# A change to a kernel

A Trainium2 kernel in Tile. Each change is traced through the code before it is run; then its result is given, and at the end why.

## The inputs

From the reference program:

~~~python
D_MODEL = 1024
BATCH = 1
SEQ = 1024
DEPTH = 2
D_RWKV = D_MODEL // 2
RWKV_HEAD = 64
RWKV_HEADS = D_RWKV // RWKV_HEAD
D_CONV = D_MODEL - D_RWKV
CONV_WIDTH = 3
LORA_W = 64
LORA_A = 64
LORA_G = 128
D_IN_A = 3 * D_RWKV + LORA_W + LORA_A + LORA_G
D_IN_B = 3 * D_CONV
D_IN = D_IN_A + D_IN_B
GN_EPS = 64e-5
SSM_GROUP = 16
SSM_GROUPS = D_MODEL // SSM_GROUP
SSM_STATE = 64
SSM_CHUNK = 128
D_FF = 4 * D_MODEL
D_PLE = 256
RMS_EPS = 1e-6
kernel_name = 'hybrid_rwkv7_shortconv_s5_block'
~~~

The reference program's inputs, by name, type and shape:

~~~text
x: float32 [1, 1024, 1024]
p: float32 [2, 1, 1024, 256]
l0_norm_mix: float32 [1024]
l0_w_in: float32 [1024, 3328]
l0_shift_mu: float32 [1792]
l0_w0: float32 [512]
l0_w_lora_up: float32 [64, 512]
l0_a0: float32 [512]
l0_a_lora_up: float32 [64, 512]
l0_g_lora_up: float32 [128, 512]
l0_k_k: float32 [512]
l0_k_a: float32 [512]
l0_r_k: float32 [8, 64]
l0_ln_w: float32 [512]
l0_ln_b: float32 [512]
l0_conv_w: float32 [3, 512]
l0_w_out: float32 [1024, 1024]
l0_norm_ffn: float32 [1024]
l0_ffn_up: float32 [1024, 4096]
l0_ffn_down: float32 [4096, 1024]
l0_norm_ple: float32 [1024]
l0_ple_gate: float32 [1024, 1024]
l0_ple_proj: float32 [256, 1024]
l1_norm_mix: float32 [1024]
l1_lambda_re: float32 [64, 64]
l1_lambda_im: float32 [64, 64]
l1_log_step: float32 [64]
l1_b_re: float32 [64, 64, 16]
l1_b_im: float32 [64, 64, 16]
l1_c_re: float32 [64, 16, 64]
l1_c_im: float32 [64, 16, 64]
l1_d_skip: float32 [1024]
l1_glu_w1: float32 [1024, 1024]
l1_glu_w2: float32 [1024, 1024]
l1_norm_ffn: float32 [1024]
l1_ffn_up: float32 [1024, 4096]
l1_ffn_down: float32 [4096, 1024]
l1_norm_ple: float32 [1024]
l1_ple_gate: float32 [1024, 1024]
l1_ple_proj: float32 [256, 1024]
norm_final: float32 [1024]
~~~

## The kernel

This version passes the check below. Parts that the changes do not touch are left out, as marked.

~~~python
import math
import concourse.bass as bass
from concourse import mybir
from concourse.masks import make_identity
F32 = mybir.dt.float32
F32R = mybir.dt.float32r
AF = mybir.ActivationFunctionType
ALU = mybir.AluOpType
PSUM = bass.MemoryType.PSUM
DRAM = bass.MemoryType.DRAM
P = 128
T = 1024
D = 1024
ND = D // P
H = 512
EPS = 1e-6
NG = 2
S5_AT, S5_EACH, S5_FFN = 74, 8, 30
S5_STEPS = (0, 7, 8, 9, 10, 12, 13, 16, 18, 19), (9, 11, 13, 15, 17, 20)
FFN_UP = (1, 1, 1, 2, 3, 0, 0, 0)
FFN_U = (1, 1, 4)
FFN_D = (0, 0, 3, 7)
# ... lines 23 to 31 stand in the diff
        self.pools = pools
    def tile(self, *a, tag, **k):
        return self.pools[tag].tile(*a, tag=tag, **k)
class Turns:
    def __init__(self, *pools):
        self.pools, self.n = pools, 0
    def tile(self, *a, tag, **k):
        pool, tag = self.pools[self.n % len(self.pools)]
        self.n += 1
        return pool.tile(*a, tag=tag, **k)
class Trunk:
    def __init__(self, tc, ins, out):
        self.tc, self.nc, self.i, self.out = tc, tc.nc, ins, out
    def setup(self, cp):
        nc, i = self.nc, self.i
        self.cp = cp
        self.ident = cp.tile([P, P], F32, name="ident")
        make_identity(nc, self.ident)
# ... lines 50 to 55 left out
    def setup2(self):
        nc, i, cp = self.nc, self.i, self.cp
        self.columns(("l0_shift_mu", "l0_w0", "l0_a0", "l0_k_k", "l0_k_a", "l0_r_k", "l0_ln_w", "l0_ln_b", "l0_conv_w",
                      "l0_norm_ffn", "l0_norm_ple", "l1_norm_mix", "l1_norm_ffn", "l1_norm_ple", "norm_final"), nc.scalar)
        self.cst = self.mp.tile([P, 448], F32, name="cst")
        nc.scalar.dma_start(self.cst, i["consts"][:, 0:448])
        signs = cp.tile([P, 2], F32, name="signs")
        nc.scalar.dma_start(signs, i["consts"][:, 448:450])
        self.msc = self.cst[:, 0:128]
        self.lmask = self.cst[:, 128:320]
# ... lines 66 to 71 stand in the diff
        self.glu0 = mp.tile([P, 512], F32, name="glu0")
        nc.scalar.dma_start(self.glu0, i["l0_g_lora_up"])
        self.reset = mp.tile([P, 512], F32, name="reset")
        nc.gpsimd.memset(self.reset, 1.0)
        nc.gpsimd.memset(self.reset.rearrange("p (c t) -> p c t", t=64)[:, :, 0:1], 0.0)
        self.carry = mp.tile([P, 16], F32, name="carry")
        nc.gpsimd.memset(self.carry, 0.0)
        self.ucarry = mp.tile([P, 8], F32, name="ucarry")
        nc.gpsimd.memset(self.ucarry, 0.0)
        self.gneps = mp.tile([P, 1], F32, name="gneps")
        nc.vector.memset(self.gneps, 64e-5)
        self.oneka = mp.tile([P, 4], F32, name="oneka")
        nc.vector.tensor_scalar(self.oneka, self.c("l0_k_a", 0, 4), -0.5, 1.0, ALU.mult, ALU.add)
        self.halfka = mp.tile([P, 4], F32, name="halfka")
        nc.vector.tensor_scalar(self.halfka, self.c("l0_k_a", 0, 4), 0.5, 0.0, ALU.mult, ALU.add)
        self.halfb = mp.tile([P, 8], F32, name="halfb")
        for n, t in enumerate(("l0_w0", "l0_a0")):
            nc.vector.tensor_scalar(self.halfb[:, 4 * n:4 * n + 4], self.c(t, 0, 4), 0.5, 0.0, ALU.mult, ALU.add)
    def columns(self, names, q):
# ... lines 91 to 104 left out
        ps = self.pc.tile([P, H], F32, tag="a", name="ps_cv")
        nc.tensor.transpose(ps[:, :P], rows, self.ident)
# ... lines 107 to 109 left out
    def c(self, name, j, n=1):
        t, k = self.col[name]
        return t[:, k + j:k + j + n]
    def wload(self, ap, kt, cols, pool=None):
        nc = self.nc
        n = kt * cols
        raw = self.wp.tile([P, 1024], F32, tag="wraw", name="wraw")
        nc.sync.dma_start(raw[:, :n].rearrange("p (k c) -> p k c", k=kt), ap)
        hi = (pool or self.wp).tile([P, 1024], F32R, tag="whi", name="whi")
        lo = (pool or self.wp).tile([P, 1024], F32R, tag="wlo", name="wlo")
        nc.scalar.copy(hi[:, :n], raw[:, :n])
# ... lines 121 to 128 left out
        nc.tensor.matmul(ps, wh, xh, start=start, stop=False)
        nc.tensor.matmul(ps, wh, xl, start=False, stop=False)
        nc.tensor.matmul(ps, wl, xh, start=False, stop=stop)
    def pair(self, pool, shape, tag, bufs=None):
        return tuple(pool.tile(shape, F32R, tag=tag + x, name=tag + x, bufs=bufs) for x in "hl")
    def prep(self, gain, split=True, eng=None, known={}, late=False):
        st = {"xn": [{}, {}], "n": [0, 0], "acc": [None, None], "rstd": [known.get(0), known.get(1)]}
        def done(j, hf):
            nc = self.nc
            s = self.hv(j, hf)
            if split:
                xn = self.pair(self.prp, [P, H], "pr")
                nc.scalar.activation(xn[0], s, AF.Copy, scale=self.c(gain, j))
                nc.vector.scalar_tensor_tensor(xn[1], s, self.c(gain, j), xn[0].bitcast(F32), ALU.mult, ALU.subtract)
# ... lines 143 to 145 left out
            st["acc"][hf] = self.sumsq(s, st["acc"][hf], eng=eng)
            st["n"][hf] += 1
            if st["n"][hf] == ND and not late:
                st["rstd"][hf] = self.rstd(st["acc"][hf])
# ... lines 150 to 152 left out
    def sumsq(self, s, acc, bufs=(2, 4), eng=None):
        nc = self.nc
        if acc is None:
            acc = self.np_.tile([P, H], F32, tag="acc", name="acc", bufs=bufs[0])
            nc.scalar.activation(acc, s, AF.Square)
        else:
            sq = self.np_.tile([P, H], F32, tag="sq", name="sq", bufs=bufs[1])
            nc.scalar.activation(sq, s, AF.Square)
            (eng or nc.vector).tensor_add(acc, acc, sq)
        return acc
    def rstd(self, *args):
        r = self.rstd_steps(*args)
        next(r)
        return next(r)[0]
    def rstd_steps(self, *accs, pool=None, tag="m"):
        nc = self.nc
        pool = pool or self.pm
        cols = [slice(t * P, (t + 1) * P) for t in range(4)]
        n = len(accs)
        ps = pool.tile([P, H], F32, tag=tag, name="ps_ms")
        for m, acc in enumerate(accs):
            for t, c in enumerate(cols):
                nc.tensor.matmul(ps[:, 4 * m + t:4 * m + t + 1], acc[:, c], self.meanw[:, 0:1], start=True, stop=True)
        sd = self.cp.tile([P, 8], F32, tag="sd8", name="sd8")
        nc.scalar.activation(sd[:, :4 * n], ps[:, :4 * n], AF.Sqrt, bias=self.eps)
        q = self.cp.tile([P, 8], F32, tag="rs8", name="rs8")
        nc.vector.reciprocal(q[:, :4 * n], sd[:, :4 * n])
        yield
        out = []
        for m in range(n):
            ps = pool.tile([P, H], F32, tag=tag, name="ps_rs")
            for t, c in enumerate(cols):
                nc.tensor.matmul(ps[:, c], q[:, 4 * m + t:4 * m + t + 1].broadcast_to([P, P]), self.ident, start=True, stop=True)
            r = self.np_.tile([P, H], F32, tag="rstd", name="rstd")
            nc.scalar.copy(r, ps)
            out.append(r)
        yield out
    def ffn(self, l, xn, rstd, done, hook):
        nc = self.nc
        V, G, A = nc.vector, nc.gpsimd, nc.scalar
# ... lines 193 to 224 left out
            dw[d] = tuple(self.wp.tile([P, 8, P], F32R, tag=t, name=t) for t in ("whi", "wlo"))
# ... lines 226 to 228 left out
        def u_run(k):
# ... lines 230 to 235 left out
            first = (1, 0) if m < 4 else (0, 1)
# ... lines 237 to 239 left out
                    st[hf, "ps"] = pool.tile([P, H], F32, tag=tag, name="ps_up")
# ... lines 241 to 275 left out
        def d_run(d):
# ... lines 277 to 279 left out
            X, Y, Z = (self.pq.tile([P, H], F32, tag="d", name="ps_dn" + x) for x in "xyz")
# ... lines 281 to 292 left out
        def d_plain(d, wh, wl):
            st, jp = sts[d // 4], d % 4
            for hf in range(2):
                for m in range(2):
                    ps = self.pq.tile([P, H], F32, tag="d", name="ps_dn")
                    for kk in range(2):
                        x = st[2 * kk + hf]
                        self.mm3(ps, wh[:, 2 * kk + m], wl[:, 2 * kk + m], x[0], x[1], kk == 0, kk == 1)
                        if kk == 0:
# ... lines 302 to 316 left out
        for k in range(-6, ND_ + 3):
            d = d_run(k) if 0 <= k < ND_ else iter(())
            u = u_run(k) if k >= -5 else iter(())
            for s in range(8):
                if s < 7:
                    next(d, 0)
                for _ in range(FFN_UP[s]):
                    next(u, 0)
                for f in due.pop(8 * k + s, ()):
                    f()
            for q in d, u:
                next(q, 0)
        assert not due
    def load_p(self, l, hf):
        nc = self.nc
        pt = self.pair(self.pp, [P, 2, H], "pT")
# ... lines 333 to 335 left out
        for f in range(2):
            ps = self.pm.tile([P, H], F32, tag="m", name="ps_pt")
            for t in range(4):
                nc.tensor.transpose(ps[:, t * P:(t + 1) * P], raw[:, t, f * P:(f + 1) * P], self.ident)
            nc.scalar.copy(pt[0][:, f], ps)
            nc.vector.tensor_sub(pt[1][:, f], ps, pt[0][:, f].bitcast(F32))
        return pt
    def ple(self, l, xn, rstd, pt, done, side):
        nc = self.nc
        gate, proj = self.i[f"l{l}_ple_gate"], self.i[f"l{l}_ple_proj"]
        wp = None
        per = -(-len(side) // 13)
        for j0 in range(0, ND, 2):
# ... lines 349 to 353 left out
            for ks in ((range(6), range(6, 8)) if j0 == 0 else (range(8),)):
                for n, hf in ((0, 0), (0, 1), (1, 0), (1, 1)):
                    j = js[n]
                    if ks[0] == 0:
                        ps[j, hf] = self.pd.tile([P, H], F32, tag="d", name="ps_g")
# ... lines 359 to 364 left out
                    for k in range(2):
                        self.mm3(pp, wp[0][:, k, cs], wp[1][:, k, cs], pt[hf][0][:, k], pt[hf][1][:, k], k == 0, k == 1)
                    g = self.ep.tile([P, H], F32, tag="e", name="g_ple")
                    nc.vector.tensor_mul(g, ps[j, hf], rstd[hf])
# ... lines 369 to 373 left out
                    for _ in range(per):
                        if side:
                            next(side.pop(0), 0)
    def m0_x(self, hf, j, st):
# ... lines 378 to 381 left out
        ps = self.pc.tile([P, H], F32, tag="b", name="ps_xt") if hf == 0 else self.pd.tile([P, H], F32, tag="d", name="ps_xt")
        for t in range(4):
            nc.tensor.transpose(ps[:, t * P:(t + 1) * P], raw[:, t], self.ident)
        if hf == 0:
            xt = self.hp.tile([P, H], F32, name="h", tag=f"hm{j}")
            self.hm.append(xt)
            nc.vector.tensor_copy(xt, ps)
            self.x_split(xt, j, st)
        else:
            xt = self.ep.tile([P, H], F32, tag="ec", name="xt", bufs=4)
            nc.scalar.copy(xt, ps)
            nc.sync.dma_start(self.hscr[j], xt)
        st["acc"] = self.sumsq(xt, st.get("acc"), (1, 1), nc.gpsimd)
        yield
    def x_split(self, xt, j, st):
        nc = self.nc
        pr = self.pair(self.prp, [P, H], "pr")
        nc.scalar.activation(pr[0], xt, AF.Copy, scale=self.c("l0_norm_mix", j))
        nc.vector.scalar_tensor_tensor(pr[1], xt, self.c("l0_norm_mix", j), pr[0].bitcast(F32), ALU.mult, ALU.subtract)
        st.setdefault("xn", []).append(pr)
# ... lines 402 to 406 left out
            self.x_split(xt, j, st)
    def zmm(self, st, col, out):
        w = self.wload(self.i["l0_w_in"][:, col:col + P].rearrange("(k p) c -> p k c", p=P), 8, P)
        yield
        xn = st["xn"]
        ps = self.pd.tile([P, H], F32, tag="d", name="ps_z")
        for k in range(8):
# ... lines 414 to 421 stand in the diff
        ps = []
        yield from self.zmm(st, n * P, ps)
        z = self.zp.tile([P, H + 1], F32, tag="z", name="z")
        nc.vector.tensor_mul(z[:, 1:], ps[0], st["rstd"])
        nc.gpsimd.tensor_copy(z[:, 0:1], self.carry[:, n:n + 1])
        nc.gpsimd.tensor_copy(self.carry[:, n:n + 1], z[:, H:H + 1])
        d = self.ep.tile([P, H], F32, tag="ez", name="zd", bufs=2)
        nc.gpsimd.tensor_sub(d, z[:, :H], z[:, 1:])
        o = pool.tile([P, H], F32, tag=tag, name=tag, bufs=bufs)
        nc.vector.scalar_tensor_tensor(o, d, self.c("l0_shift_mu", n), z[:, 1:], ALU.mult, ALU.add)
# ... lines 432 to 434 left out
        if tag == "sg":
            nc.scalar.activation(o, o, AF.Tanh, scale=0.5)
            nc.gpsimd.tensor_scalar(o, o, 0.5, 0.5, ALU.mult, ALU.add)
        yield
    def z(self, st, p):
        out = st.setdefault(p, {})
        return [self.zshift(st, p + 4 * n, self.rkp, t, out, b) for n, t, b in ((1, "k", 1), (0, "r", 1), (2, "v", 2))]
    def lora(self, st):
        return [self.zshift(st, 12, self.rp, "tw", st), self.zshift(st, 13, self.rp, "sg", st, 2)]
    def conv(self, st, j, out):
# ... lines 445 to 448 left out
        def c1():
            ps = []
            yield from self.zmm(st, base + 512 + j * P, ps)
            s["zc"] = e("zc")
            nc.vector.tensor_mul(s["zc"], ps[0], st["rstd"])
            yield
        def c2():
            ps = []
            yield from self.zmm(st, base + 1024 + j * P, ps)
            zx = e("zx")
            nc.vector.tensor_mul(zx, ps[0], st["rstd"])
# ... lines 460 to 464 left out
            nc.scalar.activation(o, u[:, 2:], AF.Copy, scale=self.c("l0_conv_w", j))
            nc.vector.scalar_tensor_tensor(o, u[:, 1:H + 1], self.c("l0_conv_w", 4 + j), o, ALU.mult, ALU.add)
            nc.vector.scalar_tensor_tensor(o, u[:, 0:H], self.c("l0_conv_w", 8 + j), o, ALU.mult, ALU.add)
            nc.gpsimd.tensor_mul(o, o, st["rstd"])
            yield
        def c3():
            ps = []
            yield from self.zmm(st, base + j * P, ps)
            o = s["o"]
            nc.vector.tensor_mul(o, o, ps[0])
            out[4 + j] = self.split(o, self.rp, "yb", 2)
# ... lines 476 to 493 left out
    def rwkv_f(self, st, p, cx):
# ... lines 495 to 498 left out
        kk = cx["kk"] = e("kk")
        nc.scalar.activation(kk, k, AF.Copy, scale=self.c("l0_k_k", p))
        sq = e("kksq")
        nc.scalar.activation(sq, kk, AF.Square)
        ps = self.pc.tile([P, H], F32, tag="a", name="ps_w")
        nc.tensor.matmul(ps, self.lwa[0:64, fs], tw[0:64], start=True, stop=True)
        sw = e("sw")
        nc.scalar.activation(sw, ps, AF.Tanh, bias=self.halfb[:, p:p + 1], scale=0.5)
        nc.gpsimd.tensor_scalar(sw, sw, 0.5, 0.5, ALU.mult, ALU.add)
        L = cx["L"] = e("L")
        nc.vector.tensor_tensor_scan(L, self.reset, sw, 0.0, ALU.mult, ALU.add)
        ps = self.pc.tile([P, H], F32, tag="a", name="ps_a")
        nc.tensor.matmul(ps, self.lwa[64:128, fs], tw[64:128], start=True, stop=True)
        at = cx["at"] = e("at")
        nc.scalar.activation(at, ps, AF.Tanh, bias=self.halfb[:, 4 + p:5 + p], scale=0.5)
        v8 = lambda t: t.rearrange("p (c t) -> p c t", t=64)
        eL = cx["eL"] = self.rp.tile([P, 8, 65], F32, tag="eL", name="eL", bufs=1)
        nc.gpsimd.memset(eL[:, :, 0:1], 1.0)
        nc.scalar.activation(eL[:, :, 1:65], v8(L), AF.Exp, scale=-CLOG)
        nc.scalar.activation(L, L, AF.Exp, scale=CLOG)
        DC = cx["DC"] = self.rp.tile([P, 8], F32, tag="DC", name="DC", bufs=3)
        nc.gpsimd.tensor_copy(DC.rearrange("p (c o) -> p c o", o=1), eL[:, :, 64:65])
        yield
        ps = self.pc.tile([P, H], F32, tag="a", name="ps_ss")
        for t in range(4):
            nc.tensor.matmul(ps[:, 2 * t:2 * t + 2], sq[:, t * P:(t + 1) * P], self.bd[:, 0:P:64], start=True, stop=True)
        rn = self.rp.tile([P, 8], F32, tag="g1", name="rn", bufs=2)
        nc.vector.tensor_scalar_max(rn, ps[:, 0:8], 1e-24)
# ... lines 527 to 533 stand in the diff
            nc.tensor.transpose(ps[:, t * P:(t + 1) * P], sq[:, t * P:(t + 1) * P], self.ident)
        nc.vector.tensor_mul(kk, kk, ps)
        yield
    def rwkv_a(self, st, p, cx):
        nc = self.nc
        r, k, v = (st[p][t] for t in "rkv")
        cx["v"], cx["sg"] = v, st["sg"]
        kk, enL, at, eL = cx["kk"], cx["L"], cx["at"], cx["eL"]
        e = lambda n: self.ep.tile([P, H], F32, tag="ea", name=n, bufs=5)
# ... lines 543 to 647 stand in the diff
        fs = slice(p * P, (p + 1) * P)
        Yv = Y
        s1 = self.rp.tile([P, 8], F32, tag="g1", name="g1", bufs=2)
        nc.vector.tensor_reduce(s1, Yv, mybir.AxisListType.X, ALU.add)
        nc.vector.tensor_scalar_mul(s1, s1, 1.0 / 64)
        bc = lambda t: t.rearrange("p (u o) -> p u o", o=1).broadcast_to([P, 8, 64])
        yield
        nc.vector.tensor_sub(Yv, Yv, bc(s1))
        sq = self.ep.tile([P, H], F32, tag="eb", name="gsq", bufs=1)
        nc.scalar.activation(sq, Y.rearrange("p c i -> p (c i)"), AF.Square)
        s2 = self.rp.tile([P, 8], F32, tag="g2", name="g2", bufs=2)
        yield
        nc.vector.tensor_reduce(s2, sq.rearrange("p (u i) -> p u i", i=64), mybir.AxisListType.X, ALU.add)
        nc.scalar.activation(s2, s2, AF.Sqrt, bias=self.gneps, scale=1.0 / 64)
# ... lines 662 to 669 stand in the diff
        y2 = sq
        for h in range(2):
            for c in range(2):
                nc.scalar.copy(y2.rearrange("p (c t) -> p c t", t=64)[64 * h:64 * h + 64, c:8:2],
# ... lines 674 to 679 stand in the diff
        out[p] = self.split(y2, self.rp, "ya", 2)
        yield
    def split(self, t, pool=None, tag="pr", bufs=None):
        nc = self.nc
        pr = self.pair(pool or self.prp, [P, H], tag, bufs)
        nc.scalar.copy(pr[0], t)
        nc.vector.tensor_sub(pr[1], t, pr[0].bitcast(F32))
        return pr
    def inverse(self, SB, cx):
        nc = self.nc
        quads = [slice(32 * q, 32 * q + 32) for q in range(4)]
        nt = lambda q, c, cb: SB[quads[q], c, 64 + 32 * cb:96 + 32 * cb]
        c8 = lambda n: self.rp.tile([P, 8, 32], F32, tag="inv", name=n, bufs=4)
        fl = lambda t: t.rearrange("p c t -> p (c t)")
        lm = lambda i, s=slice(0, P): self.lmask[s, 32 * i:32 * i + 32].rearrange("p (o t) -> p o t", o=1).broadcast_to([s.stop - s.start, 8, 32])
        pv = lambda ps: ps[:, :256].rearrange("p (c t) -> p c t", c=8)
        R = c8("R")
        for q, s in enumerate(quads):
            nc.vector.tensor_mul(R[s], SB[s, :, 64 + 32 * (q % 2):96 + 32 * (q % 2)], lm(0, s))
        nc.vector.tensor_add(R, R, lm(5))
        Tm = c8("Tm")
        nc.vector.transpose(fl(Tm), fl(R))
        yield
        for lv in range(1, 5):
            px = pv(self.pc.tile([P, H], F32, tag="a", name="ps_ix"))
            for c in range(8):
                for q, s in enumerate(quads):
                    nc.tensor.matmul(px[s, c], nt(q, c, q % 2), Tm[s, c], start=True, stop=True)
            X = c8("X")
            nc.vector.tensor_mul(X, px, lm(lv))
            yield
            pt = pv(self.pc.tile([P, H], F32, tag="a", name="ps_it"))
            for c in range(8):
                for s in quads:
                    nc.tensor.matmul(pt[s, c], R[s, c], X[s, c], start=True, stop=True)
            T2 = c8("T2")
            nc.vector.tensor_add(T2, Tm, pt)
            R = c8("R2")
            nc.vector.transpose(fl(R), fl(T2))
            Tm = T2
            yield
        px = pv(self.pc.tile([P, H], F32, tag="a", name="ps_fx"))
        X = c8("X21")
        for c in range(8):
            for b in (0, 2):
                nc.tensor.matmul(px[quads[b + 1], c], nt(b, c, 1), Tm[quads[b], c], start=True, stop=True)
        for b in (0, 2):
            nc.vector.tensor_copy(X[quads[b + 1]], px[quads[b + 1]])
        yield
        pt = pv(self.pc.tile([P, H], F32, tag="a", name="ps_ft2"))
        Rf = self.rp.tile([P, 8, 64], F32, tag="Rf", name="Rf", bufs=2)
        for c in range(8):
            for b in (0, 2):
                nc.tensor.matmul(pt[quads[b], c], X[quads[b + 1], c], R[quads[b + 1], c], start=True, stop=True)
        for b in (0, 2):
            q0, q1 = quads[b], quads[b + 1]
            nc.gpsimd.memset(Rf[q1, :, 0:32], 0.0)
            nc.gpsimd.tensor_copy(Rf[q1, :, 32:64], R[q1])
            nc.gpsimd.tensor_copy(Rf[q0, :, 0:32], R[q0])
            nc.scalar.copy(Rf[q0, :, 32:64], pt[q0])
        cx["Rf"] = Rf
        yield
    def s5_tables(self, pool, sp, keep_p):
        nc, i = self.nc, self.i
        V = nc.vector
# ... lines 745 to 749 left out
        def add(a, b):
# ... lines 751 to 753 left out
        def aff(a, m, c):
            o = t(); V.tensor_scalar(o, a, float(m), float(c), ALU.mult, ALU.add); return o
# ... lines 756 to 762 left out
        def doub(E):
            return mul(E, aff(E, 1.0, 2.0))
# ... lines 765 to 767 left out
        def lam(nm):
# ... lines 769 to 772 left out
            nc.tensor.transpose(ps[:, 0:64], raw, self.ident[0:64, 0:64])
# ... lines 774 to 779 left out
        nc.sync.dma_start(ls, i["l1_log_step"].rearrange("(o g) -> o g", o=1).broadcast_to([P, 64]))
        x = t("lsc")
        V.tensor_scalar(x, ls, -100.0, 1.0 / 128, ALU.max, ALU.mult)
        E = em1(x)
        for _ in range(4):
            E = doub(E)
        E = aff(E, 1.0, 1.0)
        for _ in range(3):
            E = mul(E, E)
        step = keep(E, "step")
        x = mul(lre, step)
        x2 = t("x2")
        V.tensor_scalar(x2, x, -80.0, 1.0 / 128, ALU.max, ALU.mult)
        E = em1(x2)
        for _ in range(7):
            E = doub(E)
# ... lines 796 to 824 left out
        inv = t("inv")
        V.reciprocal(inv, den)
        inv = keep(inv, "invl")
# ... lines 828 to 840 left out
        for _ in range(3):
# ... lines 842 to 848 left out
        ps = self.pm.tile([P, H], F32, tag="m", name="ps_lam")
        nc.tensor.transpose(ps[:, 0:64], raw, self.ident[0:64, 0:64])
        eye = pool.tile([P, 16], F32, name="eye")
# ... lines 852 to 863 left out
    def s5_piece(self, pc, pool):
# ... lines 865 to 867 left out
        G = nc.gpsimd
        V = nc.vector
# ... lines 870 to 884 left out
        ps = self.pm.tile([P, H], F32, tag="m", name="ps_c")
# ... lines 886 to 888 left out
        X = pool.tile([P, 2, NG, 16], F32, tag="cx", name="cx", bufs=2)
        V.tensor_scalar_mul(X.rearrange("p n g c -> p (n g c)"), ps[:, 0:32 * NG], self.nsgn)
        X = [X[:, 0], X[:, 1]]
# ... lines 892 to 902 left out
        W = self.s5w[pc]
# ... lines 904 to 920 left out
        ps = self.pm.tile([P, H], F32, tag="m", name="ps_bl")
# ... lines 922 to 927 left out
        ps = self.pm.tile([P, H], F32, tag="m", name="ps_k")
# ... lines 929 to 934 left out
        R = 64 * 240
# ... lines 936 to 940 left out
    def s5_phases(self, pc, pool):
        nc = self.nc
        G = nc.gpsimd
        E = pool.tile([P, 2, P], F32, tag="s5p", name="phase", bufs=1)
# ... lines 945 to 958 left out
    def s5_u(self, j, rstd, pool):
# ... lines 960 to 965 left out
        Z = pool.tile([P, 8, 8, 16], F32, tag="Z", name="Z", bufs=1)
# ... lines 967 to 972 left out
        Y = pool.tile([P, 8, 8, 16], F32, tag="Y", name="Y", bufs=2)
        return {"Z": Z, "Y": Y}
    def s5_t(self, i, cj, q, pool):
# ... lines 976 to 981 left out
        R = 64 * 240
        nc.sync.dma_start(toep, self.toep[256:256 + P * R].rearrange("(p g c) -> p g c", p=P, g=64)[:, 4 * i:4 * i + 4, 0:P])
        ps = self.pm.tile([P, H], F32, tag="m", name="ps_u2")
        for g in range(4):
            nc.tensor.transpose(ps[:, g * P:(g + 1) * P], cj["Z"][:, 4 * b + g].rearrange("p s c -> p (s c)"), self.ident)
        U = q["U"] = pool.tile([P, 4, P], F32, tag="U", name="U", bufs=3)
        nc.scalar.copy(U, ps.rearrange("p (g c) -> p g c", g=4))
        rc = q["rc"] = pool.tile([P, 2, 2, P], F32, tag="rc", name="rc", bufs=2)
        for n in range(2):
            nc.scalar.activation(rc[:, :, n], self.later.rearrange("p (o c) -> p o c", o=1).broadcast_to([P, 2, P]), AF.Copy,
                                 scale=self.rho[:, 2 * i + n:2 * i + n + 1])
    def s5_x(self, i, q, pool):
        nc = self.nc
        V, G = nc.vector, nc.gpsimd
        w, U = q["w"], q["U"]
        v = lambda t: t.rearrange("p (r n c) -> p r n c", r=2, n=2)
        px = self.pd.tile([P, H], F32, tag="d", name="ps_x")
# ... lines 999 to 1019 left out
    def s5_y(self, i, cj, q):
# ... lines 1021 to 1023 left out
        py = [self.pd.tile([P, H], F32, tag="d", name="ps_y") for g in range(NG)]
        for n in range(2):
            for g in range(NG):
                nc.tensor.matmul(py[g][:, n * P:(n + 1) * P], q["U"][:, NG * n + g], toep[:, NG * n + g], start=n == 0, stop=False,
                                 skip_group_check=True)
        for n in range(2):
            for r in range(2):
                for g in range(NG):
                    rows = slice(64 * g, 64 * g + 64)
                    nc.tensor.matmul(py[g][:, n * P:(n + 1) * P], h[rows, r, n], w[rows, n, (NG + r) * P:(NG + r + 1) * P],
                                     start=False, stop=r == 1, skip_group_check=True)
        for g in range(NG):
            nc.scalar.copy(cj["Y"][:, :, 4 * b + g:4 * b + 4:2].rearrange("p t n c -> p n t c"),
                           py[g][:, 0:2 * P].rearrange("p (n t c) -> p n t c", n=2, t=8))
    def s5_out(self, cj, pool):
        nc = self.nc
        Y = cj["Y"]
        y = pool.tile([P, T], F32, tag="y", name="y", bufs=1)
        ys = y.rearrange("p (c s) -> p s c", s=8)
        for b in range(2):
            ps = self.pm.tile([P, H], F32, tag="m", name="ps_y1")
            for t in range(4):
                nc.tensor.transpose(ps[:, t * P:(t + 1) * P], Y[:, 4 * b + t].rearrange("p g c -> p (g c)"), self.ident)
            nc.scalar.activation(ys[:, 4 * b:4 * b + 4], ps.rearrange("p (t c) -> p t c", t=4), AF.Gelu_apprx_tanh)
        return [self.split(y[:, hf * H:(hf + 1) * H]) for hf in range(2)]
    def s5(self, st, done):
        nc, tc = self.nc, self.tc
        with tc.tile_pool(name="s5u", bufs=1, reuse_waits="tile") as pool, tc.manual_schedule(engines={mybir.EngineType.PE}):
            N = 2 * ND
# ... lines 1053 to 1059 left out
            for s in range(-2, N + 2):
                if 0 <= s - 2 < N:
                    self.s5_y(s - 2, cj[(s - 2) // 2], q.pop(s - 2))
                if 0 <= s < N:
                    self.s5_x(s, q[s], pool)
                if 0 <= s + 1 < N:
                    self.s5_t(s + 1, cj[(s + 1) // 2], q.setdefault(s + 1, {}), pool)
                if s - 2 >= 0 and s % 2 == 1:
                    v.append(self.s5_out(cj.pop((s - 2) // 2), pool))
                if s % 2 == 0 and s // 2 + 1 < ND:
                    cj[s // 2 + 1] = self.s5_u(s // 2 + 1, st["rstd"], pool)
        with tc.tile_pool(name="glu", bufs=3, reuse_waits="tile") as ep:
            for j in range(ND):
# ... lines 1073 to 1075 left out
                for hf in range(2):
                    pp = []
                    for w in (w2, w1):
# ... lines 1079 to 1081 left out
                        pp.append(ps)
# ... lines 1083 to 1088 left out
    def turn(self, hf, jj, t, scale):
        nc = self.nc
        ps = self.pm.tile([P, H], F32, tag="m", name="ps_ft")
        for q in range(4):
            nc.tensor.transpose(ps[:, q * P:(q + 1) * P], self.hv(jj * 4 + q, hf)[:, t * P:(t + 1) * P], self.ident)
        o = self.xp.tile([P, H], F32, tag="ot%d" % jj, name="ot", bufs=(8, 3)[jj])
        nc.vector.scalar_tensor_tensor(o, ps, scale, self.gbc[:, jj * H:(jj + 1) * H], ALU.mult, ALU.mult)
        return o
    def finish(self):
        nc = self.nc
        self.gbc = self.xp.tile([P, D], F32, name="gbc", bufs=1)
        nc.sync.dma_start(self.gbc, self.i["norm_final"].rearrange("(o d) -> o d", o=1).broadcast_to([P, D]))
        ot = {}
        n, acc = [0, 0], [None, None]
        def done(j, hf):
            acc[hf] = self.sumsq(self.hv(j, hf), acc[hf])
# ... lines 1105 to 1111 left out
            for t in range(4):
                nc.tensor.matmul(ps[:, t:t + 1], acc[hf][:, t * P:(t + 1) * P], self.meanw[:, 0:1], start=True, stop=True)
# ... lines 1114 to 1117 left out
            for t in range(4):
                rows = self.out[0, hf * H + t * P:hf * H + (t + 1) * P, :]
                o = ot[hf, t]
                nc.scalar.activation(o, o, AF.Copy, scale=rs[:, t:t + 1])
                nc.sync.dma_start(rows[:, 0:H], o)
                nc.sync.dma_start(rows[:, H:D], self.turn(hf, 1, t, rs[:, t:t + 1]))
        return done
    def mixer0(self, hp, cp):
        tc, nc = self.tc, self.nc
        i = self.i
        from contextlib import ExitStack
        with ExitStack() as st:
# ... lines 1130 to 1138 stand in the diff
            self.np_ = E(tc.tile_pool(name="np0", bufs=2, reuse_waits="tile"))
            self.rkp = E(tc.tile_pool(name="rk", bufs=5, reuse_waits="tile"))
            self.hp, self.hm = hp, []
            self.mp = mp
            self.setup(cp)
            self.state = [None] * 4
            with tc.manual_schedule(engines={mybir.EngineType.PE}):
# ... lines 1146 to 1148 left out
    def mixer0_run(self):
        nc, hp = self.nc, self.hp
        def go(crit, jobs, units):
            jobs = list(jobs)
# ... lines 1153 to 1157 left out
            def unit():
                while cur[1] < len(jobs):
                    if cur[0] != cur[1]:
                        cur[0] = cur[1]
                        for q in (cur[1], cur[1] + 1):
                            if q < len(jobs) and q not in begun:
                                begun.add(q)
                                next(jobs[q], None)
                    try:
                        next(jobs[cur[1]])
# ... lines 1168 to 1173 left out
            while crit or later:
                crit += [c[0] for c in later if step >= c[2]]
                later = [c for c in later if step < c[2]]
                for c in list(crit):
                    if next(c, self) is self:
# ... lines 1179 to 1184 left out
        def swap():
            yield
            for j in range(ND):
                nc.gpsimd.dma_start(self.hscr2[j], self.hm[j])
            self.hm = []
            for j in range(ND):
                t = hp.tile([P, H], F32, name="h", tag=f"hm{j}")
                nc.gpsimd.dma_start(t, self.hscr[j])
                self.hm.append(t)
        def scale0():
            yield
            acc = None
            for j in range(ND):
                t = self.ep.tile([P, H], F32, tag="ec", name="hq", bufs=4)
                nc.sync.dma_start(t, self.hscr2[j])
                yield
                acc = self.sumsq(t, acc, (1, 1), nc.gpsimd)
            for _ in range(12):
                yield
            r = self.rstd_steps(acc, pool=self.pc, tag="a")
            next(r)
# ... lines 1206 to 1214 stand in the diff
        a = lambda n: (self.rwkv_a(st(n), n % 4, cx[n]), NA)
        c = lambda n: (self.rwkv_c(n % 4, cx[n]), NCH)
        g = lambda n: (self.rwkv_g(n % 4, cx[n], ya if n < 4 else yb), NG_)
        C = lambda n: self.conv(st(4 * (n // 4)), n % 4, ya if n < 4 else yb)
        z = lambda n: self.z(st(n), n % 4)
        W = lambda ks, y: self.w_out(ks, y)
        X = lambda hf, s: [self.m0_x(hf, j, s) for j in range(ND)]
        def mix(a, b, n):
            a, b = list(a), list(b)
            for q in (a, b):
                next(q[0])
            def it(js):
                for m, q in enumerate(js):
                    if m + 1 < len(js):
                        next(js[m + 1])
                    yield from q
            ia, ib = it(a), it(b)
            yield
            while True:
                alive = False
                for q in [ia] + [ib] * n:
                    if next(q, self) is not self:
                        alive = True
                        yield
                if not alive:
                    return
        xs = X(0, A)
        pre = self.lora(A) + z(0)
        pre = pre[:1] + pre[2:3] + pre[1:2] + pre[3:]
        for q in xs[:1]:
            next(q)
        for q in pre[:2]:
            next(q)
        for q in xs[1:]:
            next(q)
        for q in xs[:2]:
            next(q)
        for q in xs[2:]:
            next(q)
            for o in pre[:2]:
                next(o)
        for _ in range(2):
            for o in pre[:2]:
# ... lines 1258 to 1269 stand in the diff
        for cr, js, u in zip(crit, MIX_JOBS, MIX_UNITS[1:]):
            jobs = []
            for q in js.split():
                arg = q[1:]
                jobs += kinds[q[0]](int(arg) if q[0] in "Cz" else arg)
            go(cr, jobs, u)
    def build(self, layers=(0, 1), stop=None):
        tc, nc = self.tc, self.nc
        from contextlib import ExitStack
        with ExitStack() as st:
            E = st.enter_context
            cp = E(tc.tile_pool(name="const", bufs=1, reuse_waits="tile"))
            dp = E(tc.tile_pool(name="dram", bufs=1, space=DRAM))
# ... lines 1283 to 1287 left out
            self.wp = E(tc.tile_pool(name="wp", bufs=2, reuse_waits="tile"))
            hp1 = E(tc.tile_pool(name="hp1", bufs=1, reuse_waits="tile"))
            with tc.tile_pool(name="pr0", bufs=8, reuse_waits="tile") as self.prp:
                self.mixer0(hp1, cp)
            self.np_ = E(tc.tile_pool(name="np", bufs=2, reuse_waits="tile"))
            self.prp = E(tc.tile_pool(name="pr", bufs=16, reuse_waits="tile"))
            self.pm = E(tc.tile_pool(name="pm", bufs=2, space=PSUM, reuse_waits="tile"))
            self.pu = E(tc.tile_pool(name="pu", bufs=2, space=PSUM, reuse_waits="tile"))
            self.pq = E(tc.tile_pool(name="pq", bufs=4, space=PSUM, reuse_waits="tile"))
            self.pd = Turns((self.pu, "u"), (self.pu, "u"), *[(self.pq, "d")] * 4)
            hp = E(tc.tile_pool(name="hp", bufs=1, reuse_waits="tile"))
# ... lines 1299 to 1301 left out
            r0 = self.np_.tile([P, H], F32, tag="rstd", name="rstd")
            nc.sync.dma_start(r0, self.rscr)
            st, done = self.prep("l0_norm_ffn", eng=nc.gpsimd, known={0: r0})
            s5p = E(tc.tile_pool(name="s5p", bufs=1, reuse_waits="tile"))
# ... lines 1306 to 1311 left out
            for l in range(2):
# ... lines 1313 to 1319 left out
                if l == 0:
                    s5q = s1.enter_context(tc.tile_pool(name="s5q", bufs=1, reuse_waits="tile"))
# ... lines 1322 to 1325 left out
                with ExitStack() as s2:
                    self.fp = s2.enter_context(tc.tile_pool(name=f"fp{l}", bufs=10, reuse_waits="tile"))
                    self.up = s2.enter_context(tc.tile_pool(name=f"up{l}", bufs=2, reuse_waits="tile"))
                    hook = None
                    if l == 0:
                        with tc.tile_pool(name="s5tmp", bufs=1, reuse_waits="tile") as tp:
                            self.s5_tables(tp, s5q, s5p)
                        t5 = s2.enter_context(tc.tile_pool(name="s5tab", bufs=1, reuse_waits="tile"))
                        def hook(at):
                            for n, gs in enumerate(pieces(t5, range(S5_FFN))):
                                for g, steps in zip(gs, S5_STEPS):
                                    for s in steps:
                                        at(0, S5_AT + S5_EACH * n + s, lambda g=g: next(g, 0))
                    with tc.manual_schedule(engines={mybir.EngineType.PE}):
                        self.ffn(l, st["xn"], st["rstd"], done2, hook)
                if l == 0:
                    st1, done1 = self.prep("l1_norm_mix", split=False)
                elif stop is not None:
                    done1 = lambda j, hf: None
                else:
                    self.xp = E(tc.tile_pool(name="xpo", bufs=8, reuse_waits="tile"))
                    done1 = self.finish()
                with tc.tile_pool(name=f"pp{l}", bufs=2, reuse_waits="tile") as self.pp, tc.tile_pool(name=f"ep2{l}", bufs=3, reuse_waits="tile") as self.ep:
                    rs = self.rstd_steps(*st2["acc"])
                    next(rs)
                    pt = [self.load_p(l, 0)]
                    pt.append(self.load_p(l, 1))
                    rstd = next(rs)
                    with ExitStack() as s2:
                        side = []
                        if l == 0:
                            t5 = s2.enter_context(tc.tile_pool(name="s5tab2", bufs=1, reuse_waits="tile"))
                            side = pieces(t5, range(S5_FFN, 64 // NG))
                        self.ple(l, st2["xn"], rstd, pt, done1, [q for a, b in side for q in [a] * 4 + [b] + [a, b] * 5 + [a]])
# ... lines 1360 to 1362 left out
    def dump(self):
        with self.tc.tile_pool(name="xpo", bufs=8, reuse_waits="tile") as self.xp:
# ... lines 1365 to 1389 left out
def kernel(**inputs):
# ... lines 1391 to 1396 left out
    for name, a in list(inputs.items()) + [("consts", consts())]:
        a = _np.ascontiguousarray(a)
        arrays[f"in_{name}_dram"] = a
        args[name] = nc.dram_tensor(f"in_{name}_dram", a.shape, mybir.dt.from_np(a.dtype), kind="ExternalInput").ap()
# ... lines 1401 to 1406 left out
~~~

## The check

Each version is built for the chip and then run in the instruction-level simulator with its race detector on. The run must end, and the outputs must be finite and agree with the reference within bounds. A version can fail by a data race, a semaphore race, a deadlock, NaN or inf, wrong values, a read of memory that it has not written, or a refusal by the build. The simulator fills memory that was never written with NaN and refuses most reads of bytes that still belong to an earlier tile. Tile gives a tile its slot at its first write; tiles of one tag take their slots in the order in which the code first writes them, while other ready work may be reordered; a deadlock over slots is found when the kernel is built.

## Change 1, to the kernel above

~~~diff
--- before.py
+++ after.py
@@ -23,9 +23,9 @@
 FFN_RELU = (7, 7)
 FFN_T = {"T1": (2, 5), "T2": (0, 9), "T3": (0, 9), "T4": (4, 5)}
 FFN_LO = 1
-MIX_STEPS = [26, 28, 7, 6, 13]
-MIX_UNITS = [19, 52, 78, 51, 73, 47, 57, 42, 44, 38, 5]
-MIX_JOBS = ['z1 C0', 'C1 z2 C2 W45a', 'z3 X3', 'W67a M L z4 W01a', 'C4 z5', 'z6 W23a C5', 'z7 S W45b R', 'C6 W01b', 'C7 W67b', 'W2b W3b', '']
+MIX_STEPS = [15, 15, 5, 6, 8]
+MIX_UNITS = [19, 48, 64, 72, 72, 48, 40, 48, 40, 40, 24]
+MIX_JOBS = ['z1 C0', 'z2 C1 W45a', 'z3 C2 X3', 'N M L z4 W01a', 'z5 C4', 'z6 W23a', 'z7 C5 S', 'W45b R C6', 'W01b C7', 'W67b W2b W3b', '']
 CLOG = math.exp(-0.5)
 class TwoPools:
     def __init__(self, **pools):
@@ -66,6 +66,8 @@
         self.bd = self.cst[:, 320:448]
         self.sgn, self.nsgn = signs[:, 0:1], signs[:, 1:2]
         mp = self.mp
+        self.eye = mp.tile([P, 64], F32, name="eye")
+        nc.vector.tensor_add(self.eye, self.ident[:, 0:64], self.ident[:, 64:128])
         self.lwa = mp.tile([P, 512], F32, name="lwa")
         nc.scalar.dma_start(self.lwa[0:64], i["l0_w_lora_up"])
         nc.scalar.dma_start(self.lwa[64:128], i["l0_a_lora_up"])
@@ -414,8 +416,6 @@
             self.mm3(ps, w[0][:, k], w[1][:, k], xn[k][0], xn[k][1], k == 0, k == 7)
             if k < 7 or "rstd" not in st:
                 yield
-        if "rstd" not in st:
-            st["rstd"] = list(self.rstd_steps(st["acc"], pool=self.pc, tag="a"))[1][0]
         out.append(ps)
     def zshift(self, st, n, pool, tag, out, bufs=1):
         nc = self.nc
@@ -527,7 +527,7 @@
         nc.scalar.activation(rn, rn, AF.Sqrt)
         nc.vector.reciprocal(rn, rn)
         nc.scalar.copy(sq.rearrange("p (n i) -> p n i", i=64), rn.rearrange("p (n o) -> p n o", o=1).broadcast_to([P, 8, 64]))
-        for _ in range(5):
+        for _ in range(3):
             yield
         ps = self.pc.tile([P, H], F32, tag="a", name="ps_rn")
         for t in range(4):
@@ -543,105 +543,122 @@
         v8 = lambda t: t.rearrange("p (c t) -> p c t", t=64)
         k2 = e("k2")
         nc.vector.tensor_scalar(k2, at, self.halfka[:, p:p + 1], self.oneka[:, p:p + 1], ALU.mult, ALU.add)
-        yield
-        nc.vector.tensor_mul(k2, k2, k)
-        yield
-        RA = cx["RA"] = self.rp.tile([P, 8, 128], F32, tag="RA", name="RA", bufs=2)
-        KB = cx["KB"] = self.rp.tile([P, 2, 8, 64], F32, tag="KB", name="KB", bufs=1)
-        nc.vector.tensor_mul(RA[:, :, 0:64], v8(r), eL[:, :, 1:65])
-        yield
-        nc.vector.tensor_mul(KB[:, 0], v8(k2), v8(enL))
-        rk = cx["bo"] = self.rp.tile([P, H], F32, tag="rk", name="rk", bufs=3)
-        nc.vector.scalar_tensor_tensor(rk, r, self.c("l0_r_k", p), k2, ALU.mult, ALU.mult)
-        yield
         bk = at
         nc.vector.scalar_tensor_tensor(bk, at, 1.0, kk, ALU.add, ALU.mult)
-        yield
-        nc.vector.scalar_tensor_tensor(RA[:, :, 64:128], v8(kk), -1.0, eL[:, :, 0:64], ALU.mult, ALU.mult)
-        yield
+        RA = cx["RA"] = self.rp.tile([P, 2, 8, 64], F32, tag="RA", name="RA", bufs=2)
+        KB = cx["KB"] = self.rp.tile([P, 2, 8, 64], F32, tag="KB", name="KB", bufs=1)
         nc.vector.scalar_tensor_tensor(KB[:, 1], v8(bk), 0.5, v8(enL), ALU.mult, ALU.mult)
+        nc.vector.scalar_tensor_tensor(RA[:, 1], v8(kk), -1.0, eL[:, :, 0:64], ALU.mult, ALU.mult)
+        yield
+        nc.vector.tensor_mul(RA[:, 0], v8(r), eL[:, :, 1:65])
+        nc.vector.tensor_mul(k2, k2, k)
         yield
         SC = cx["SC"] = [self.rp.tile([P, 8, P], F32, tag="SC", name="SC", bufs=4) for _ in range(2)]
-        for m in (1, 0):
+        def scores(m):
             for g in range(2):
                 ps = self.pc.tile([P, H], F32, tag="a", name="ps_sc")
                 for q in range(4):
                     for h in range(2):
                         hs = slice(64 * h, 64 * h + 64)
-                        nc.tensor.matmul(ps[hs, q * P:(q + 1) * P], KB[hs, m, 4 * g + q], RA[hs, 4 * g + q], start=True, stop=True)
+                        nc.tensor.matmul(ps[hs, q * P:(q + 1) * P].rearrange("p (a t) -> p a t", a=2), KB[hs, m, 4 * g + q],
+                                         RA[hs, :, 4 * g + q], start=True, stop=True)
                 nc.vector.tensor_mul(SC[m][:, 4 * g:4 * g + 4], ps.rearrange("p (c t) -> p c t", c=4),
                                      self.msc.rearrange("p (o t) -> p o t", o=1).broadcast_to([P, 4, P]))
-                yield
+        scores(1)
+        nc.vector.tensor_mul(KB[:, 0], v8(k2), v8(enL))
+        rk = cx["bo"] = self.rp.tile([P, H], F32, tag="rk", name="rk", bufs=3)
+        nc.vector.scalar_tensor_tensor(rk, r, self.c("l0_r_k", p), k2, ALU.mult, ALU.mult)
+        yield
+        inv = self.inverse(SC[1], cx)
+        next(inv)
+        scores(0)
+        yield
         ps = self.pc.tile([P, H], F32, tag="a", name="ps_bo")
         nc.tensor.matmul(ps, self.bd, rk, start=True, stop=True)
         nc.vector.tensor_mul(rk, ps, v)
-        yield from self.inverse(SC[1], cx)
-        yield
-    def by_token(self, src, tag):
-        nc = self.nc
-        ps = self.pc.tile([P, H], F32, tag="b", name="ps_" + tag)
+        yield from inv
+    def by_token(self, src, t, name):
+        nc = self.nc
+        ps = self.pc.tile([P, H], F32, tag="b", name="ps_" + name)
         for q in range(4):
             nc.tensor.transpose(ps[:, q * P:(q + 1) * P], src[:, q * P:(q + 1) * P], self.ident)
-        t = self.rp.tile([P, 8, 64], F32, tag=tag, name=tag, bufs=1)
         for h in range(2):
             for c in range(2):
                 nc.scalar.copy(t[64 * h:64 * h + 64, c:8:2], ps[64 * c:64 * c + 64].rearrange("p (q f) -> p q f", f=P)[:, :, 64 * h:64 * h + 64])
-        return t
     def rwkv_c(self, p, cx):
         nc = self.nc
         DC, RA, (SK, SB), Rf, v = (cx[n] for n in ("DC", "RA", "SC", "Rf", "v"))
         hs = [slice(64 * h, 64 * h + 64) for h in range(2)]
-        def mm(ps, a, b, start, stop):
+        c8 = lambda n, k=1: self.rp.tile([P, 8, 64], F32, tag=n, name=n, bufs=k)
+        def bank(name, tag="b"):
+            return self.pc.tile([P, H], F32, tag=tag, name=name).rearrange("p (c f) -> p c f", f=64)
+        def mm(ps, c, a, b, start=True, stop=True):
             for s in hs:
-                nc.tensor.matmul(ps[s, 0:64], a[s], b[s], start=start, stop=stop, skip_group_check=True)
-        def bank(name):
-            return self.pc.tile([P, H], F32, tag="b", name=name)
-        V = self.by_token(v, "Vt")
-        yield
-        kb = cx["KB"].rearrange("p m c t -> p m (c t)")
-        K = self.by_token(kb[:, 0], "Kt")
-        yield
-        B = self.by_token(kb[:, 1], "Bt")
-        yield
-        Y = self.rp.tile([P, 8, 64], F32, tag="Y", name="Y", bufs=1)
+                nc.tensor.matmul(ps[s, c], a[s], b[s], start=start, stop=stop, skip_group_check=True)
+        def each(ps, a, b):
+            for c in range(8):
+                mm(ps, c, a[:, c], b[:, c])
+        V, At, K, B = c8("Vt"), c8("At"), c8("Kt"), SB[:, :, 64:128]
+        flat = lambda t: t.rearrange("p c t -> p (c t)")
+        self.by_token(v, V, "Vt")
+        yield
+        self.by_token(flat(RA[:, 1]), At, "At")
+        yield
+        kb = cx["KB"]
+        self.by_token(flat(kb[:, 0]), K, "Kt")
+        yield
+        self.by_token(flat(kb[:, 1]), B, "Bt")
+        yield
+        X = SK[:, :, 64:128]
+        px = bank("ps_x")
+        each(px, X, V)
+        nc.scalar.copy(X, px)
+        yield
+        pw = bank("ps_wc")
+        each(pw, Rf, At)
+        W = At
+        nc.scalar.copy(W, pw)
+        pu = bank("ps_u")
+        each(pu, Rf, X)
+        U = c8("U")
+        nc.scalar.copy(U, pu)
+        yield
+        pt = bank("ps_t")
+        each(pt, W, B)
+        T = Rf
+        nc.vector.tensor_add(T, pt, self.eye.rearrange("p (o t) -> p o t", o=1).broadcast_to([P, 8, 64]))
+        py = bank("ps_yr")
+        each(py, W, SB[:, :, 0:64])
+        Yr = RA[:, 0]
+        nc.vector.tensor_add(Yr, Yr, py)
+        yield
+        pG = bank("ps_g", "g")
+        for c in range(8):
+            mm(pG, c, K[:, c], V[:, c], c == 0, False)
+            mm(pG, c, B[:, c], U[:, c], False, False)
+        Sh = c8("Sh")
         S = self.state[p]
-        small = lambda n, k=2: self.rp.tile([P, 64], F32, tag=n, name=n, bufs=k)
+        last = cx["last"]
         for c in range(8):
-            first = S is None
-            D_c = DC[:, c:c + 1]
-            pa = bank("ps_c")
-            mm(pa, SK[:, c, 64:128], V[:, c], True, first)
-            if not first:
-                mm(pa, RA[:, c, 64:128], S, False, True)
-            rhs = small("rhs")
-            nc.scalar.copy(rhs, pa[:, 0:64])
-            pS = bank("ps_s")
-            mm(pS, K[:, c], V[:, c], True, False)
-            if not first:
-                SD = small("SD")
-                nc.scalar.activation(SD, S, AF.Copy, scale=D_c)
-            yield
-            pb = bank("ps_sa")
-            mm(pb, Rf[:, c], rhs, True, True)
-            SA = small("SA")
-            nc.scalar.copy(SA, pb[:, 0:64])
-            py = bank("ps_y")
-            mm(py, SK[:, c, 0:64], V[:, c], True, False)
-            if not first:
-                mm(py, RA[:, c, 0:64], S, False, False)
-            yield
-            mm(pS, B[:, c], SA, False, True)
-            mm(py, SB[:, c, 0:64], SA, False, True)
-            Sn = self.rp.tile([P, 64], F32, tag="S%d" % p, name="Sn", bufs=1) if first else S
-            if first:
-                nc.vector.tensor_scalar_mul(Sn, pS[:, 0:64], D_c)
-            else:
-                nc.vector.scalar_tensor_tensor(Sn, pS[:, 0:64], D_c, SD, ALU.mult, ALU.add)
-            nc.vector.tensor_copy(Y[:, c], py[:, 0:64])
-            S = Sn
-            yield
+            if S is not None:
+                mm(pG, c, T[:, c], S, False, c == 7)
+            cx.setdefault("S", []).append(S)
+            if c < 7 or not last:
+                Sn = Sh[:, c + 1] if c < 7 else self.rp.tile([P, 64], F32, tag="S%d" % p, name="Sn", bufs=1)
+                nc.scalar.activation(Sn, pG[:, c], AF.Copy, scale=DC[:, c:c + 1])
+                S = Sn
+            if c < 7:
+                yield
         self.state[p] = S
-        cx["Y"] = Y
+        py = bank("ps_y")
+        for c in range(8):
+            mm(py, c, SK[:, c, 0:64], V[:, c], c == 0, False)
+            mm(py, c, SB[:, c, 0:64], U[:, c], False, False)
+            if cx["S"][c] is not None:
+                mm(py, c, Yr[:, c], cx["S"][c], False, c == 7)
+        Y = cx["Y"] = c8("Y")
+        nc.scalar.copy(Y, py)
+        yield
     def rwkv_g(self, p, cx, out):
         nc = self.nc
         Y, bo = cx["Y"], cx["bo"]
@@ -662,8 +679,7 @@
         nc.vector.reciprocal(s2, s2)
         yield
         nc.vector.tensor_mul(Yv, Yv, bc(s2))
-        for _ in range(2):
-            yield
+        yield
         ps = self.pc.tile([P, H], F32, tag="b", name="ps_yt")
         for q in range(4):
             nc.tensor.transpose(ps[:, q * P:(q + 1) * P], Y[:, 2 * q:2 * q + 2].rearrange("p c i -> p (c i)"), self.ident)
@@ -674,6 +690,7 @@
                                ps[64 * c:64 * c + 64].rearrange("p (q f) -> p q f", f=P)[:, :, 64 * h:64 * h + 64])
         nc.scalar.activation(y2, y2, AF.Identity, bias=self.c("l0_ln_b", p), scale=self.c("l0_ln_w", p))
         nc.vector.tensor_add(y2, y2, bo)
+        yield
         ps = self.pc.tile([P, H], F32, tag="b", name="ps_gt")
         nc.tensor.matmul(ps, self.glu0[:, fs], cx["sg"], start=True, stop=True)
         nc.vector.tensor_mul(y2, y2, ps)
@@ -1130,9 +1147,10 @@
             E = st.enter_context
             mp = E(tc.tile_pool(name="m0c", bufs=1, reuse_waits="tile"))
             self.pd = E(tc.tile_pool(name="pd0", bufs=3, space=PSUM, reuse_waits="tile"))
-            self.pc = E(tc.tile_pool(name="pcb", bufs=3, space=PSUM, reuse_waits="tile"))
+            pcb = E(tc.tile_pool(name="pcb", bufs=2, space=PSUM, reuse_waits="tile"))
             pca = E(tc.tile_pool(name="pca", bufs=2, space=PSUM, reuse_waits="tile"))
-            self.pc = TwoPools(a=pca, b=self.pc)
+            pcg = E(tc.tile_pool(name="pcg", bufs=1, space=PSUM, reuse_waits="tile"))
+            self.pc = TwoPools(a=pca, b=pcb, g=pcg)
             self.ep = E(tc.tile_pool(name="m0e", bufs=2, reuse_waits="tile"))
             self.zp = E(tc.tile_pool(name="m0z", bufs=2, reuse_waits="tile"))
             self.rp = E(tc.tile_pool(name="m0r", bufs=2, reuse_waits="tile"))
@@ -1206,9 +1224,16 @@
             yield
             yield
             nc.gpsimd.dma_start(self.rscr, next(r)[0])
+        def scale(st):
+            yield
+            r = self.rstd_steps(st["acc"], pool=self.pc, tag="a")
+            next(r)
+            yield
+            st["rstd"] = next(r)[0]
+            yield
         A, B = {}, {}
         ya, yb = {}, {}
-        cx = [{} for _ in range(8)]
+        cx = [{"last": n > 3} for n in range(8)]
         st = lambda n: A if n < 4 else B
         NA, NCH, NF, NG_, F1 = MIX_STEPS
         f = lambda n, at=NCH - NF: (self.rwkv_f(st(n), n % 4, cx[n]), NF, at)
@@ -1258,12 +1283,21 @@
                 next(o)
         go([], xs, 0)
         self.setup2()
+        r = scale(A)
+        next(r)
+        for _ in range(4):
+            next(pre[2])
+        next(r)
+        for _ in range(4):
+            next(pre[2])
+        next(r)
         go([], pre[:3], 0)
         go([f(0, 0)], pre[3:], MIX_UNITS[0])
         y = {"a": ya, "b": yb}
         kinds = {"C": C, "z": z, "W": lambda q: W([int(x) for x in q[:-1]], y[q[-1]]),
                  "X": lambda q: [mix(X(1, B), C(int(q)), 3)], "M": lambda q: [self.m0_x2(B)], "L": lambda q: self.lora(B),
-                 "S": lambda q: [swap()], "R": lambda q: [scale0()]}
+                 "S": lambda q: [swap()], "R": lambda q: [scale0()],
+                 "N": lambda q: [mix([scale(B)], W([6, 7], ya), 5)]}
         crit = [[a(0), f(1, F1)], [c(0), a(1), f(2)], [g(0), c(1), a(2), f(3)], [g(1), c(2), a(3), f(4)],
                 [g(2), c(3), a(4), f(5)], [g(3), c(4), a(5), f(6)], [g(4), c(5), a(6), f(7)], [g(5), c(6), a(7)],
                 [g(6), c(7)], [g(7)], []]
~~~

### Trace

1. The hunks, in order.
- Constants: `MIX_STEPS` becomes [15, 15, 5, 6, 8]; `MIX_UNITS` and `MIX_JOBS` are regrouped, with a new job `N`.
- `setup2`: new tile `eye` [128, 64] in pool `m0c`.
- `zmm`: computing `rstd` inside it is removed.
- `rwkv_f`: five idle yields become three.
- `rwkv_a`: reordered; `RA` becomes [P, 2, 8, 64], 2 slots; `KB` keeps 1 slot; the inverse starts before `scores(0)`.
- `by_token` takes its destination. `rwkv_c` is rewritten: tiles Vt, At, Kt, U, Sh and Y with one slot each, in-place writes into SC, Rf, At and RA, and bank `g`.
- `rwkv_g`: yields moved.
- PSUM: pcb goes from 3 to 2, pcg of 1 is new. `scale`, `cx["last"]` and the priming calls are new.

2. PSUM total: pd0 3, pcb 2, pca 2, pcg 1 make 8 banks of 2 KiB, exactly the eight per partition that the Trainium skill's PSUM page gives. The SBUF total cannot be formed from the printed lines.

3. Does any reader need `rstd` before `scale(A)` writes it? `pre[0]` and `pre[1]` take one call for the weight load, six in the `xs[2:]` loop (k=0..5), and two more (k=6, k=7). At k=7 `"rstd" not in st` still holds, so the generator yields before `out.append(ps)`. The first `next(r)` on `scale(A)` reaches its bare yield, the second emits the statistic, the third sets `st["rstd"]`. `pre[2]` takes eight calls: load and k=0..6. Only after that does `go([], pre[:3], 0)` read `st["rstd"]`. For B, job `N` precedes `L` and `z4`.

4. Is the new algebra the old one? Old: SA = Rfᵀ(X + AᵀS), with X = SKₐᵀV. New: `each(pw, Rf, At)` gives W = RfᵀAᵀ and `each(pu, Rf, X)` gives U = RfᵀX, so SA = U + W S. `T` = I + WᵀB, used as lhsT, gives S + BᵀW S. `Yr` = R + Wᵀ SB_r gives RᵀS + SB_rᵀW S. `eye` adds the two column halves of the identity, so each 64-partition half has its own unit matrix. `Sn` scales the sum by DC, as the old D·pS + D·S did. The values agree.

5. Does `pG` lose sums by its start flags? Only c=0 has `start=True`, once for each 64-partition half. The skill says that such a matmul clears the bits of the bank on the quadrants written; c=1..7 find clear bits and overwrite, then `B`/`U` and `T`/`S` add. For S None at c=0 the third product is skipped. `py` follows the same pattern. In `each`, every group is one matmul, so clearing bits loses no data.

6. In-place writes. `X` is overwritten after `px` reads it; `W = At` after `pw` reads it; `T = Rf` only after `pu` has read Rf; `B` lands in SB columns 64:128 after the inverse of the same head pair is done. Tile orders each of these by data dependency on one tile.

7. Yields per generator. New `rwkv_a`: four of its own plus ten left of the inverse's eleven, 14. New `rwkv_c`: four transposes, X, U, Yr, seven in the loop, one last: 15. `rwkv_f` gives 5 and `rwkv_g` 6. Against `MIX_STEPS`, NA is 15 where the count is 14; old NA was 26 where the old generator had 23, so it is a planning number that need not be exact. NCH=15, NF=5 and NG_=6 match.

8. Now one-slot tags across neighbours. `KB` has `bufs=1`, and the group `[c(0), a(1), f(2)]` steps `c(0)` then `a(1)` each round (`for c in list(crit): if next(c, self) is self`). Only `f` carries a start step. The lines that set up the two-element entries are left out; the tuples for `a` and `c` carry no offset, so both are taken from step 0. Even aligning ends would give 15 − 15 = 0.

9. The old order by hand: `c(0)` read KB in its steps 2 and 3 (Kt, Bt); `a(1)` first wrote KB in its step 4. The reads came first, so one slot was enough.

10. The new order by hand.
- Step 1: `c(0)` transposes v. `a(1)` writes `KB[:, 1]`, the first write of KB(1), on VectorE.
- Step 2: `c(0)` transposes `RA[:, 1]`; `a(1)` writes `RA[:, 0]`.
- Step 3: `c(0)` transposes `kb[:, 0]` of KB(0). `a(1)` then runs `scores(1)`, whose matmuls read `KB[hs, 1, ...]` of KB(1).
- Step 4: `c(0)` transposes `kb[:, 1]` of KB(0), the last read of that tile.

So KB(1) is first written before KB(0) has had its last two reads.

11. Can Tile postpone KB(1)'s write until the reads are done? VectorE work may be held back, so the write alone is no fault. But mixer 0 is entered under `tc.manual_schedule(engines={mybir.EngineType.PE})`, which keeps the TensorE order as coded. In that order `scores(1)` of step 3 stands before the `kb[:, 1]` transposes of step 4. KB(1) needs KB(0)'s only slot; KB(0) is released by the step 4 transposes; those stand behind `scores(1)`; `scores(1)` needs KB(1). That is a closed cycle.

12. Could another buffer break it? KB(0) is read nowhere else and copied nowhere earlier: `self.by_token(flat(kb[:, 1]), B, "Bt")` is the only source of B. The extra `At` transpose pushed these reads one step later, while the write moved three steps earlier.

13. Other slots. SC has 4, two per head pair, and `a(2)` writes only after `c(0)`'s group. RA has 2, Rf 2, rk 3, DC 3: enough. eL has 1, but `f(2)` starts at step 10, after `a(1)` reads it in steps 1 and 2. Y has 1; `g(0)` finishes in six steps and `c(1)` writes Y in step 15. `pG` is drained before the next `c`.

14. Weighing: algebra, PSUM flags and `rstd` order hold. The fault met first is the cycle over KB's one slot in the second critical group, independent of timing and found when the kernel is built. What remains uncertain is the unseen start of the two-element entries and how strictly the manual order binds. The forecast is a deadlock.

Verdict before the run: it deadlocks (chance of passing: 22 in 100).

### Result

The version deadlocked.

~~~text
DeadlockException: Deadlock detected!
Tile Rf_3172 (needed by I-3189, InstMemset from kernel.py::753) is waiting for a slot of tag 'Rf' (without tag= or offset=, a tile's tag is its name) of pool 'm0r' (bufs=2); all of that tag's slots are held by Rf_1195, Rf_2103.
Tile KB_1259 (needed by I-1359, InstTensorTensor from kernel.py::568) is waiting for a slot of tag 'KB' (without tag= or offset=, a tile's tag is its name) of pool 'm0r' (bufs=1); all of that tag's slots are held by KB_583.
Tile eL_2989 (needed by I-2990, InstMemset from kernel.py::516) is waiting for a slot of tag 'eL' (without tag= or offset=, a tile's tag is its name) of pool 'm0r' (bufs=1); all of that tag's slots are held by eL_1962.
Tile u_2849 (needed by I-2850, InstTensorCopy from kernel.py::461) is waiting for a slot of tag 'u' (without tag= or offset=, a tile's tag is its name) of pool 'm0z' (bufs=1); all of that tag's slots are held by u_1884.
Tile whi_1430 (needed by I-1432, InstTensorCopy from kernel.py::122) is waiting for a slot of tag 'whi' (without tag= or offset=, a tile's tag is its name) of pool 'wp' (bufs=2); all of that tag's slots are held by whi_1270, whi_1320.
Tile wraw_1773 (needed by I-1774, InstDMACopy from kernel.py::119) is waiting for a slot of tag 'wraw' (without tag= or offset=, a tile's tag is its name) of pool 'wp' (bufs=2); all of that tag's slots are held by wraw_1428, wraw_1597.
If the tiles on a line above must be live at the same time, raise bufs= for their tag or give some of them another tag.
  line 1437, in kernel: with _tile.TileContext(nc, schedule_with_timeline_sim=True) as tc:
~~~

## Trying a fix

Steps 10 and 11 found this fault. `KB_1259`, needed by I-1359, waits for the only slot (`bufs=1`), held by `KB_583`: `scores(1)` of the next head pair stands on TensorE before the `kb[:, 1]` transposes. A repair must order both `kb` reads first; a second slot would cost 4 KiB per partition.

~~~diff
--- before.py
+++ after.py
@@ -601,12 +601,12 @@
         V, At, K, B = c8("Vt"), c8("At"), c8("Kt"), SB[:, :, 64:128]
         flat = lambda t: t.rearrange("p c t -> p (c t)")
-        self.by_token(v, V, "Vt")
-        yield
-        self.by_token(flat(RA[:, 1]), At, "At")
-        yield
         kb = cx["KB"]
         self.by_token(flat(kb[:, 0]), K, "Kt")
         yield
         self.by_token(flat(kb[:, 1]), B, "Bt")
+        yield
+        self.by_token(v, V, "Vt")
+        yield
+        self.by_token(flat(RA[:, 1]), At, "At")
         yield
         X = SK[:, :, 64:128]
~~~

Both transposes of KB now stand in steps 1 and 2 of `rwkv_c`, before `scores(1)` in step 3 of the neighbour, so the old tile can be released. No bytes are added and the values stay equal. The read of `v` moves to step 3, likely still ahead of the job that needs its slot. The waits for `Rf`, `eL` and `u` look like consequences, but one may be a second fault; the SBUF total is also unseen. Chance of passing: 77 in 100.

The patched version passed the check.

The run confirms that the transposes of the old KB in steps 1 and 2 of `rwkv_c` end the deadlock under the check; the patched version was not run on a chip. The patch cures the fault and keeps the one slot. The transposes of v and `RA[:, 1]` come two steps later. The run did not test a second KB slot, nor each hunk alone; the Rf, eL and u waits did not recur.

## Why change 1 failed

With `bufs=1`, the slot is free for the next tile only after the old tile's last reader, and under `manual_schedule` for TensorE a TensorE reader cannot run ahead of TensorE work coded before it. The first half comes from the `bufs=1` line and the message; the second is read from `manual_schedule`, whose effect is not spelled out. Before the change, both transposes of the old KB were coded before the neighbour's first KB write.

On a chip. The build stops while the instructions are being ordered, so no program exists and nothing reaches a chip.

The trace in hindsight. The forecast was right. Steps 8 to 11 decided it. Step 12 says "KB(0) is read nowhere else"; this is false, since `a(0)`'s `scores` matmuls also read it through `KB[hs, m, 4 * g + q]`. They come before `c(0)`, so the cycle stands. Recounted yields agree: 14, 15, 5 and 6; the old `rwkv_a` gave 23. Step 8 took the common start of `a` and `c` from their tuples, since the lines that set up the entries are left out, and step 11 took the binding TensorE order on trust; the KB line and the pass of the patched version fit both. No second fault was named, and none showed.

To carry over. When the steps of interleaved generators are reordered around a one-slot tag under a fixed TensorE order, check that the old tile's last TensorE read is still coded before the first TensorE instruction that needs the new tile, directly or through work on another engine.
